# A change to a kernel

A Trainium2 kernel in raw Bass. Each change is traced through the code before it is run; then its result is given, and at the end why.

## The inputs

From the reference program:

~~~python
D_MODEL = 1024
BATCH = 1
SEQ = 512
DEPTH = 2
N_MIXERS = 2
N_Q_HEADS = 16
N_KV_HEADS = 2
HEAD_DIM = 64
QKV_DIM = (N_Q_HEADS + 2 * N_KV_HEADS) * HEAD_DIM
WINDOW = 128
ATTN_BLOCK = 128
N_REL_BUCKETS = 32
REL_MAX_DISTANCE = 128
CONV_DIM = D_MODEL
CONV_WIDTH = 3
N_GROUPS = 4
EXPERTS_PER_GROUP = 8
N_EXPERTS = N_GROUPS * EXPERTS_PER_GROUP
TOP_K_IN_GROUP = 2
EXPERT_FF = 512
MOE_BLOCK = 128
RMS_EPS = 1e-5
N_ATTN_LAYERS = (DEPTH + 1) // 2
N_CONV_LAYERS = DEPTH // 2
kernel_name = "hybrid_swa_shortconv_hmoe"
_drawn_inputs = setup_inputs
def setup_inputs(seed: int = 0) -> dict:
    key = jax.random.key(seed)
    ks = jax.random.split(key, 24)
    f32 = jnp.float32
    nrm = lambda k, shape, s: (jax.random.normal(k, shape, f32) * s)
    D = D_MODEL
    return {
        "x": nrm(ks[0], (BATCH, SEQ, D), 1.0),
        "norm_mix": 1.0 + nrm(ks[1], (DEPTH, D), 0.02),
        "norm_ffn": 1.0 + nrm(ks[2], (DEPTH, D), 0.02),
        "final_norm": 1.0 + nrm(ks[3], (D,), 0.02),
        "rel_bias": nrm(ks[4], (N_REL_BUCKETS, N_Q_HEADS), 0.5),
        "attn_w_qkv": nrm(ks[5], (N_ATTN_LAYERS, D, QKV_DIM), D ** -0.5),
        "attn_b_qkv": nrm(ks[6], (N_ATTN_LAYERS, QKV_DIM), 0.02),
        "attn_w_o": nrm(ks[7], (N_ATTN_LAYERS, N_Q_HEADS * HEAD_DIM, D), (N_Q_HEADS * HEAD_DIM) ** -0.5),
        "attn_b_o": nrm(ks[8], (N_ATTN_LAYERS, D), 0.02),
        "attn_sinks": nrm(ks[9], (N_ATTN_LAYERS, N_Q_HEADS), 1.0),
        "conv_w_in": nrm(ks[10], (N_CONV_LAYERS, D, 3 * CONV_DIM), D ** -0.5),
        "conv_w": nrm(ks[11], (N_CONV_LAYERS, CONV_WIDTH, CONV_DIM), CONV_WIDTH ** -0.5),
        "conv_w_out": nrm(ks[12], (N_CONV_LAYERS, CONV_DIM, D), CONV_DIM ** -0.5),
        "moe_w_group": nrm(ks[13], (DEPTH, D, N_GROUPS), D ** -0.5),
        "moe_b_group": nrm(ks[14], (DEPTH, N_GROUPS), 0.01),
        "moe_w_expert": nrm(ks[15], (DEPTH, D, N_EXPERTS), D ** -0.5),
        "moe_b_expert": nrm(ks[16], (DEPTH, N_EXPERTS), 0.01),
        "moe_w_gate_up": nrm(ks[17], (DEPTH, N_EXPERTS, D, 2 * EXPERT_FF), D ** -0.5),
        "moe_w_down": nrm(ks[18], (DEPTH, N_EXPERTS, EXPERT_FF, D), EXPERT_FF ** -0.5),
    }
def setup_inputs(seed=0):
    import zlib
    import numpy as np
    out = dict(_drawn_inputs(seed))
    spreads = {}
    factors = {}
    for name, (base, spread) in spreads.items():
        noise = np.random.default_rng([zlib.crc32(name.encode()), seed]).standard_normal(out[name].shape)
        drawn = base * np.exp(spread * noise) if base else spread * noise
        out[name] = __import__('jax').numpy.asarray(drawn.astype(out[name].dtype))
    for name, factor in factors.items():
        out[name] = (out[name] * factor).astype(out[name].dtype)
    return out
~~~

## The kernel

This version passes the check below. Parts that the changes do not touch are left out, as marked.

~~~python
from contextlib import ExitStack
import concourse.bass as bass
from concourse import mybir
P = 128
F32 = mybir.dt.float32
I32 = mybir.dt.int32
U32 = mybir.dt.uint32
ALU = mybir.AluOpType
ACT = mybir.ActivationFunctionType
X = mybir.AxisListType.X
BLOCK = 64
BIG_SLOTS = 2
SMALL_SLOTS = 2
RMS_EPS = 1e-5
MASKED = -1e30
PAD = -3e38
WINDOW = 128
BUCKETS = 32
ARENA = 13056
MAX_DIST = 128
def bucket_bounds():
    import math
# ... lines 23 to 29 left out
def build_trunk(nc, x, norm_mix, norm_ffn, final_norm, rel_bias, w_qkv, b_qkv, w_o, b_o, sinks,
                w_in, conv_w, w_out, w_group, b_group, w_expert, b_expert, w_gate_up, w_down, out):
    _, T, D = x.shape
    TT, DT = T // P, D // P
    L, E = w_gate_up.shape[0], w_gate_up.shape[1]
    FF = w_down.shape[2]
    FT = FF // P
    NG = w_group.shape[2]
    EG = E // NG
    H = sinks.shape[1]
    HD = 64
    KV = (w_qkv.shape[2] - H * HD) // (2 * HD)
    HG = H // KV
    NR = NG + E
    ROUNDS = T // BLOCK
    HALF = D // 2
    PAIRS = E // 2
    NONE = 2 * T
    with ExitStack() as ctx:
        def sb(name, shape, dt=F32):
            return ctx.enter_context(nc.sbuf_tensor(name, shape, dt))
        def sem(name):
            return ctx.enter_context(nc.semaphore(name))
        ctx.enter_context(nc.allow_non_contiguous_dma(reason="small parameters, once"))
        big = sb("big", [P, BIG_SLOTS, DT, D])
        small = sb("small", [P, SMALL_SLOTS, FT, D])
        h = sb("h", [P, TT, D])
        xr = sb("xr", [P, TT, D])
        xt = sb("xt", [P, DT, T])
        gain = sb("gain", [P, D])
        arena = sb("arena", [P, ARENA])
        ident = sb("ident", [P, P])
        flip = sb("flip", [P, P])
        upper = sb("upper", [P, P])
        ones = sb("ones", [P, P])
        iota = sb("iota", [P, BLOCK])
        base = sb("base", [P, TT])
        wr = sb("wr", [P, DT, NR])
        br = sb("br", [P, NR])
        logitsT = sb("logitsT", [P, T])
        fold = sb("fold", [P, NR])
        eps = sb("eps", [P, 1])
        ss = sb("ss", [P, TT])
        rstd = sb("rstd", [P, TT])
        rank = sb("rank", [P, TT, E])
        dest = sb("dest", [P, TT, E])
        gate1 = sb("gate1", [P, TT])
        gate2 = sb("gate2", [P, TT])
        fullest = sb("fullest", [P, 1], I32)
        ps = [ctx.enter_context(nc.psum_tensor(f"ps{i}", [P, 512], F32)) for i in range(8)]
        toeplitz = nc.dram_tensor("toeplitz", [H, 3 * P], F32, kind="Internal").ap()
        rows_dram = [nc.dram_tensor(f"rows{l}", [2 * NONE, HALF], F32, kind="Internal").ap() for l in range(L)]
        class Carve:
            def __init__(self):
                self.at = 0
            def __call__(self, *shape):
                n = 1
                for s in shape:
# ... lines 88 to 96 left out
        cut = Carve()
# ... lines 98 to 108 left out
        sums = cut(2, HG)
        sink_e = cut(2, HG)
        rden = cut(2, HG)
        toe = probsT.rearrange("p a b c -> p (a b c)")[:, 0:3 * P]
        relT = probsT.rearrange("p a b c -> p (a b c)")[:, 3 * P:3 * P + BUCKETS]
        bo = o_flat
        bias_rev = scores.rearrange("p a b c -> p (a b c)")
        squared = keys.rearrange("p a b -> p (a b)")
        qT = xr[:].rearrange("p a (b c) -> p (a b) c", c=T)
        cut = Carve()
        c_gate = cut(2, T)
        z = cut(2, T + 2)
        conv = cut(T)
        gated = cut(DT, T)
        cw = cut(3, DT)
        cut = Carve()
        rt = cut(TT, 256)
        before = cut(TT, E)
        sel = cut(TT, 2, BLOCK)
        dcol = cut(TT, 2)
        xg = cut(DT, 2 * BLOCK)
        silu = cut(2, FF)
        hid = cut(2, FF)
        hidT = cut(2, FT, BLOCK)
        y_rows = cut(2, HALF)
        where_f = cut(2)
        where = cut(2).bitcast(I32)
        late = cut(2, 2, D)
        early = xt[:].rearrange("p (a k b) c -> p a k (b c)", a=2, k=2)
        stage = [early[:, 0], early[:, 1], late[:, 0], late[:, 1]]
        assert L == 2 and T == 512 and D == 1024 and HG == 8 and KV == 2
        x_in = [sem(f"x_in{t}") for t in range(TT)]
        rows_done = sem("rows_done")
# ... lines 142 to 150 left out
        router_in = [sem(f"router_in{l}") for l in range(L)]
        attn_in = sem("attn_in")
        rel_in = sem("rel_in")
        conv_in = [sem(f"conv_in{b}") for b in range(2)]
        w_out_in = sem("w_out_in")
        big_in = [sem(f"big_in{s}") for s in range(BIG_SLOTS)]
        small_in = [sem(f"small_in{s}") for s in range(SMALL_SLOTS)]
        h_ready = sem("h_ready")
        squares = sem("squares")
        root_ready = sem("root_ready")
        xr_ready = sem("xr_ready")
        xt_ps = sem("xt_ps")
        keys_ready = sem("keys_ready")
        xt_act = sem("xt_act")
        xt_dve = sem("xt_dve")
        toe_ready = sem("toe_ready")
        toe_out = sem("toe_out")
        bias_in = sem("bias_in")
        flip_ps = sem("flip_ps")
        bias_ready = sem("bias_ready")
        qk_ps = sem("qk_ps")
        qk_ready = sem("qk_ready")
        score_ps = sem("score_ps")
        score_ready = sem("score_ready")
# ... lines 175 to 183 left out
        mix_ps = sem("mix_ps")
        mix_used = sem("mix_used")
        gates_ps = sem("gates_ps")
        c_ready = sem("c_ready")
        conv_ready = sem("conv_ready")
# ... lines 189 to 213 left out
        main = [Stage(f"m{l}") for l in range(L)]
# ... lines 215 to 217 left out
        QUARTERS = 4
        QC = D // QUARTERS
        BIG_EXPERT = [2, 2 + E + QUARTERS + 1]
        BIG_CONV = 2 + E
        SMALL_EXPERT = [1, 1 + E]
        def big_slot(n):
            return n % BIG_SLOTS
        def small_slot(n):
            return n % SMALL_SLOTS
        def big_loaded(eng, n, more=0):
            own = sum(big_slot(m) == big_slot(n) for m in range(BIG_CONV, BIG_CONV + QUARTERS + 1) if m < n)
            eng.wait_ge(big_in[big_slot(n)], 16 * (n // BIG_SLOTS + 1 - own) + 16 * more)
        def small_loaded(eng, n, more=0):
            eng.wait_ge(small_in[small_slot(n)], 16 * (n // SMALL_SLOTS + 1) + 16 * more)
        block = ctx.enter_context(nc.Block())
        @block.sync
        def _(sp):
            def load_big(n, src, dst):
                sp.dma_start(dst, src).then_inc(big_in[big_slot(n)], 16)
            def load_small(n, src, dst):
                sp.dma_start(dst, src).then_inc(small_in[small_slot(n)], 16)
            def load_experts_over(l):
                sp.wait_ge(route_ready, l + 1)
                most = sp.value_load(fullest[0:1, 0:1], min_val=0, max_val=T)
                with sp.If(most > BLOCK):
                    with sp.Fori(1, ROUNDS) as r:
                        with sp.If(most > r * BLOCK):
                            with sp.Fori(0, PAIRS) as i:
                                sp.wait_ge(over[l].selected, r * PAIRS + i + (1 - PAIRS))
                                for j in range(2):
                                    e = bass.ds(i * 2 + j, 1)
                                    sp.dma_start(big[:, j], w_gate_up[l, e, :, :].rearrange(
                                        "a (k p) n -> p (a k) n", p=P)).then_inc(over_in[l], 16)
                                    sp.dma_start(small[:, j], w_down[l, e, :, :].rearrange(
                                        "a (k p) n -> p (a k) n", p=P)).then_inc(over_in[l], 16)
                            sp.wait_ge(over[l].down_done, r * E)
                            sp.sem_inc(sp_mark, 1)
                        with sp.Else():
                            sp.nop()
                        sp.nop()
                    sp.nop()
                with sp.Else():
                    sp.nop()
                sp.nop()
# ... lines 262 to 273 left out
            def load_experts(l, big_free, small_free):
                load_pair(l, [slice(0, 1), slice(1, 2)], big_free, small_free)
                with sp.Fori(1, PAIRS) as i:
                    load_pair(l, [bass.ds(i * 2 + j, 1) for j in range(2)],
                              [(main[l].gu_done, i * 2 - 1 + j) for j in range(2)],
                              [(main[l].down_done, i * 2 - 1 + j) for j in range(2)])
            def load_rows(l):
                sp.wait_ge(rows_done, l + 1)
                for t in range(TT):
                    sp.dma_start(stage[t], rows_dram[l].rearrange("(k t p c) d -> t p k (c d)", k=2, p=P, c=2)[t])\
                        .then_inc(rows_in[t], 16)
# ... lines 285 to 299 left out
            for q in range(QUARTERS):
                n = BIG_CONV + q
                if q == 1:
                    load_rows(0)
                dst = big[:, big_slot(n)].rearrange("p a b -> p (a b)")[:, 0:DT * 3 * QC].rearrange(
                    "p (k g n) -> p k g n", k=DT, g=3)
                if q < BIG_SLOTS:
                    sp.wait_ge(main[0].gu_done, E - BIG_SLOTS + q + 1)
                else:
                    sp.wait_ge(gates_ps, (q - BIG_SLOTS + 1) * QC // P)
                for g in range(3):
                    sp.dma_start(dst[:, :, g, :], w_in[0, :, g * D + q * QC:g * D + (q + 1) * QC]
                                 .rearrange("(k p) n -> p k n", p=P)).then_inc(conv_in[q % 2], 16)
            n = BIG_CONV + QUARTERS
            sp.wait_ge(gates_ps, (QUARTERS - BIG_SLOTS + 1) * QC // P)
            sp.dma_start(big[:, big_slot(n)], w_out[0].rearrange("(k p) n -> p k n", p=P)).then_inc(w_out_in, 16)
            load_experts(1, [(gates_ps, DT), (mix_ps, 4 * TT)],
                         [(main[0].down_done, E - 1), (main[0].down_done, E)])
            load_experts_over(1)
            load_rows(1)
            for t in range(TT):
                sp.wait_ge(xr_ready, 4 * TT + t + 1)
                sp.dma_start(out[0, t * P:(t + 1) * P, :], xr[:, t, :]).then_inc(out_done, 16)
            sp.wait_ge(out_done, 16 * TT)
        @block.gpsimd
        def _(pool):
            nc.gpsimd.memset(ident[:], 0.0).then_inc(pool_step, 1)
# ... lines 327 to 348 left out
            for l in range(L):
                S = main[l]
# ... lines 351 to 373 left out
        def _(act):
            steps = [0]
            def load_gain(i):
                src = [norm_mix[0:1, :], norm_ffn[0:1, :], norm_mix[1:2, :], norm_ffn[1:2, :],
                       final_norm.rearrange("(a d) -> a d", a=1)][i]
                act.dma_start(gain[:], src.to_broadcast([P, D])).then_inc(gain_in, 16)
            def load_router(l):
                act.dma_start(wr[:, :, 0:NG], w_group[l].rearrange("(k p) n -> p k n", p=P)).then_inc(router_in[l], 16)
                act.dma_start(wr[:, :, NG:NR], w_expert[l].rearrange("(k p) n -> p k n", p=P)).then_inc(router_in[l], 16)
                act.dma_start(br[:, 0:NG], b_group[l:l + 1, :].to_broadcast([P, NG])).then_inc(router_in[l], 16)
                act.dma_start(br[:, NG:NR], b_expert[l:l + 1, :].to_broadcast([P, E])).then_inc(router_in[l], 16)
            def root(i, t):
                if i == 0:
                    act.wait_ge(x_in[t], 16)
                elif i % 2 == 1:
                    act.wait_ge(mix_used, TT * (i - 1) + 2 * t + 2)
                else:
                    act.wait_ge(h_ready, TT * (i // 2 - 1) + t + 1)
                nc.scalar.activation(squared, h[:, t, :], ACT.Square, accum_out=ss[:, t:t + 1]).then_inc(squares, 1)
                act.wait_ge(squares, TT * i + t + 1)
                if i > 0:
                    act.wait_ge(xr_ready, TT * (i - 1) + t + 1)
                nc.scalar.activation(rstd[:, t:t + 1], ss[:, t:t + 1], ACT.Sqrt,
                                     bias=eps[:], scale=1.0 / D).then_inc(root_ready, 1)
            def take_turned(i, t):
                act.wait_ge(xt_ps, 8 * i + 2 * t + 1)
                if i == 2 and t == 0:
                    act.wait_ge(h_ready, 2)
                nc.scalar.activation(xt[:, 0:4, t * P:(t + 1) * P],
                                     ps[2 * t % 4][:].rearrange("p (a b) -> p a b", b=P), ACT.Copy).then_inc(xt_act, 1)
            def norm(i):
                for t in range(TT):
                    root(i, t)
                    if t >= 1 and i < 4:
                        take_turned(i, t - 1)
                if i < 4:
                    take_turned(i, TT - 1)
                    act.wait_ge(xr_ready, TT * (i + 1))
                    load_gain(i + 1)
# ... lines 413 to 430 left out
            nc.scalar.activation(keys[HD:P, 0, :], keys[0:HD, 0, :], ACT.Copy)
            nc.scalar.activation(keys[0:HD, 1, :], keys[HD:P, 1, :], ACT.Copy).then_inc(keys_ready, 1)
            def att_exp(u):
                b = u % 2
# ... lines 435 to 442 left out
            def att_turn(u):
                for f in range(4):
                    act.wait_ge(pT_ps, 4 * u + f + 1)
                    nc.scalar.activation(probsT[:, 2 * f:2 * f + 2],
                                         ps[4 + f % 2][:].rearrange("p (a c q) -> p a c q", a=2, c=2),
                                         ACT.Copy).then_inc(pT_ready, 1)
            def att_take_out(n):
                for f in range(2):
                    act.wait_ge(oT_ps, 2 * n + f + 1)
                    nc.scalar.activation(xt[:, 4 * f:4 * f + 4, n * P:(n + 1) * P],
                                         ps[7][:].rearrange("p (a b) -> p a b", b=P), ACT.Copy).then_inc(oT_ready, 1)
            U = TT * KV
            for u in range(U):
# ... lines 456 to 460 left out
            def router(l):
                act.wait_ge(halves_ps, l + 1)
                nc.scalar.activation(logitsT[0:NR, :], ps[4][0:NR, :], ACT.Copy).then_inc(halves_ready, 1)
                act.wait_ge(shift_ready, 2 * l + 1)
                nc.scalar.activation(rt[:, :, 16:20], rt[:, :, 16:20], ACT.Exp).then_inc(exp_ready, 1)
                act.wait_ge(shift_ready, 2 * l + 2)
                nc.scalar.activation(rt[:, :, 20:21], rt[:, :, 20:21], ACT.Exp).then_inc(exp_ready, 1)
# ... lines 468 to 473 left out
            def swish(S, n, j):
                act.wait_ge(S.gu_done, n + 1)
                nc.scalar.activation(silu[BLOCK:P, j, :], ps[2 + j][0:BLOCK, :], ACT.Silu).then_inc(S.silu_ready, 1)
            def take_hidden(S, n, j):
                act.wait_ge(S.turned, n + 1)
                nc.scalar.activation(hidT[:, j], ps[4 + j][:, 0:FT * BLOCK].rearrange("p (a b) -> p a b", a=FT),
                                     ACT.Copy).then_inc(S.hidT_ready, 1)
            def pair(S, i, last=False):
                swish(S, i * 2, 0)
# ... lines 483 to 487 left out
            def experts(l):
                S = main[l]
                take(S, 0)
                with act.Fori(0, PAIRS - 1) as i:
                    pair(S, i)
                pair(S, PAIRS - 1, last=True)
                act.wait_ge(route_ready, l + 1)
                most = act.value_load(fullest[0:1, 0:1], min_val=0, max_val=T)
                with act.If(most > BLOCK):
                    with act.Fori(1, ROUNDS) as r:
                        with act.If(most > r * BLOCK):
                            with act.Fori(0, PAIRS) as i:
                                q = r * PAIRS + i - PAIRS
                                take(over[l], q)
                                pair(over[l], q, last=True)
                        with act.Else():
                            act.nop()
                        act.nop()
                    act.nop()
                with act.Else():
                    act.nop()
            norm(1)
            router(0)
            experts(0)
            norm(2)
            for k in range(3):
                act.dma_start(cw[:, k, :], conv_w[0, k].rearrange("(j p) -> p j", p=P)).then_inc(router_in[1], 16)
            load_router(1)
            for j in range(DT):
                act.wait_ge(gates_ps, j + 1)
                if j >= 2:
                    act.wait_ge(conv_ready, j - 1)
                nc.scalar.activation(c_gate[:, j % 2, :], ps[3 * (j % 2) + 1][:], ACT.Copy).then_inc(c_ready, 1)
            norm(3)
            router(1)
            experts(1)
            norm(4)
        @block.tensor
        def _(pe):
            def turn_tile(i, t):
                pe.wait_ge(xr_ready, TT * i + t + 1)
                for half in range(2):
                    f = 2 * t + half
                    if f >= 4:
                        pe.wait_ge(xt_dve if half else xt_act, TT * i + (f - 4) // 2 + 1)
                    for a in range(4):
                        d = half * 4 + a
                        mm = nc.tensor.transpose(ps[f % 4][:, a * P:(a + 1) * P],
                                                 xr[:, t, d * P:(d + 1) * P], ident[:])
                    mm.then_inc(xt_ps, 1)
                if t == TT - 1:
                    pe.wait_ge(xt_act, TT * (i + 1))
                    pe.wait_ge(xt_dve, TT * (i + 1))
            def turn(i):
                for t in range(TT):
                    turn_tile(i, t)
            pe.wait_ge(consts_ready, 7)
            turn(0)
            wq = big[:, 0]
            wkv = small[:, 0].rearrange("p a b -> p (a b)")[:, 0:DT * 2 * KV * HD].rearrange("p (k n) -> p k n", k=DT)
            big_loaded(pe, 0)
            for j in range(DT):
                bank = 4 + j % 2
                if j >= 2:
                    pe.wait_ge(qk_ready, j - 1)
                for k in range(DT):
                    mm = nc.tensor.matmul(ps[bank][:], wq[:, k, j * P:(j + 1) * P], xt[:, k, :],
                                          start=(k == 0), stop=(k == DT - 1))
                mm.then_inc(qk_ps, 1)
# ... lines 557 to 574 left out
            U = TT * KV
# ... lines 576 to 591 left out
            def att_turn(u):
                n = u // KV
                for f in range(4):
                    pe.wait_ge(probs_ready, HG * u + 2 * f + 2)
                    if 4 * u + f >= 2:
                        pe.wait_ge(pT_ready, 4 * u + f - 1)
                    for a in range(2):
                        for c in range(2):
                            if n == 0 and c == 0:
                                continue
                            mm = nc.tensor.transpose(ps[4 + f % 2][:, (2 * a + c) * P:(2 * a + c + 1) * P],
                                                     scores[:, u % 2, 2 * f + a, c * P:(c + 1) * P], ident[:])
                    mm.then_inc(pT_ps, 1)
            def att_out(u):
                n, g = u // KV, u % KV
                if u >= 1:
                    pe.wait_ge(o_ready, u)
                first = 1 if n == 0 else 0
                for slot in range(HG):
                    if slot % 2 == 0:
                        pe.wait_ge(pT_ready, 4 * u + slot // 2 + 1)
                    hh = slot % 4 * 2 + slot // 4
                    for c in range(first, 2):
                        mm = nc.tensor.matmul(ps[6][:, hh * HD:(hh + 1) * HD], probsT[:, slot, c, :],
                                              values[:, n - 1 + c, g * HD:(g + 1) * HD],
                                              start=(c == first), stop=(c == 1))
                mm.then_inc(o_ps, 1)
            def att_turn_out(n):
                pe.wait_ge(o_ready, KV * (n + 1))
                for f in range(2):
                    if 2 * n + f >= 1:
                        pe.wait_ge(oT_ready, 2 * n + f)
                    for a in range(4):
                        mm = nc.tensor.transpose(ps[7][:, a * P:(a + 1) * P],
                                                 o_flat[:, (4 * f + a) * P:(4 * f + a + 1) * P], ident[:])
                    mm.then_inc(oT_ps, 1)
            pe.wait_ge(qk_ready, DT + 2)
            pe.wait_ge(keys_ready, 1)
            att_scores(0)
            for u in range(U):
                if u + 1 < U:
                    att_scores(u + 1)
                if u % KV == 0 and u >= KV:
                    att_turn_out(u // KV - 1)
                att_turn(u)
                att_out(u)
            att_turn_out(TT - 1)
            def project(first, weights, users, i):
                for t in range(TT):
                    for half in range(2):
                        f = 2 * t + half
                        if f >= 2:
                            pe.wait_ge(mix_used, first + f - 1)
                        for k in range(DT):
                            mm = nc.tensor.matmul(ps[6 + f % 2][:], users[:, k, t * P:(t + 1) * P],
                                                  weights[:, k, half * 512:(half + 1) * 512],
                                                  start=(k == 0), stop=(k == DT - 1))
                        mm.then_inc(mix_ps, 1)
                    if t >= 1:
                        turn_tile(i, t - 1)
                turn_tile(i, TT - 1)
            pe.wait_ge(oT_ready, 2 * TT)
            pe.wait_ge(o_ready, U)
            big_loaded(pe, 1)
            project(0, big[:, 1], xt, 1)
            def router(l):
                pe.wait_ge(router_in[l], 16 * (4 + (3 if l else 0)))
                for k in range(DT // 2):
                    for half in range(2):
                        d = half * DT // 2 + k
                        mm = nc.tensor.matmul(ps[4][half * BLOCK:half * BLOCK + NR, :], wr[:, d, :], xt[:, d, :],
                                              start=(k == 0), stop=(k == DT // 2 - 1))
                mm.then_inc(halves_ps, 1)
                pe.wait_ge(halves_ready, 2 * l + 2)
                for t in range(TT):
                    mm = nc.tensor.matmul(ps[7][:, t * NR:(t + 1) * NR], logitsT[:, t * P:(t + 1) * P], fold[:],
                                          start=True, stop=True)
                mm.then_inc(logits_ps, 1)
                pe.wait_ge(mask_ready, l + 1)
                nc.tensor.matmul(ps[5][:, 0:TT * E], upper[:], rt[:, :, 224:256], start=True, stop=False)
                pe.wait_ge(before_ready, l + 1)
                nc.tensor.matmul(ps[5][:, E:TT * E], ones[:], before[:, 0:TT - 1, :], start=False, stop=True)
                nc.tensor.matmul(ps[5][:, TT * E:(TT + 1) * E], ones[:], before[:, TT - 1, :],
                                 start=True, stop=True).then_inc(rank_ps, 1)
# ... lines 676 to 699 left out
            def down(S, n, j, w):
                pe.wait_ge(S.hidT_ready, n + 1)
                for k in range(FT):
                    for half in range(2):
                        mm = nc.tensor.matmul(ps[6 + j][half * BLOCK:(half + 1) * BLOCK, :], hidT[:, j, k, :],
                                              w[:, k, half * HALF:(half + 1) * HALF],
                                              start=(k == 0), stop=(k == FT - 1))
                mm.then_inc(S.down_done, 1)
            def experts(l):
                S = main[l]
                b0, s0 = BIG_EXPERT[l], SMALL_EXPERT[l]
                gather(S, 0)
                def pair(i, last=False):
                    for j in range(2):
                        big_loaded(pe, b0 + j, i)
                        if j == 0:
                            pe.wait_ge(S.xg_ready, i + 1)
                        gate_up(S, j, big[:, big_slot(b0 + j)])
                    pe.wait_ge(S.where_ready, i + 1)
                    turn_hidden(S, i * 2, 0)
                    small_loaded(pe, s0, i)
                    down(S, i * 2, 0, small[:, small_slot(s0)])
                    if not last:
                        gather(S, i + 1)
                    turn_hidden(S, i * 2 + 1, 1)
                    small_loaded(pe, s0 + 1, i)
                    down(S, i * 2 + 1, 1, small[:, small_slot(s0 + 1)])
                pair(0)
                with pe.Fori(1, PAIRS - 1) as i:
                    pair(i)
                pair(PAIRS - 1, last=True)
                pe.wait_ge(route_ready, l + 1)
                most = pe.value_load(fullest[0:1, 0:1], min_val=0, max_val=T)
                with pe.If(most > BLOCK):
                    with pe.Fori(1, ROUNDS) as r:
                        with pe.If(most > r * BLOCK):
                            with pe.Fori(0, PAIRS) as i:
                                q = r * PAIRS + i - PAIRS
                                gather(over[l], q)
                                pe.wait_ge(over[l].xg_ready, q + 1)
                                pe.wait_ge(over[l].where_ready, q + 1)
                                pe.wait_ge(over_in[l], (r * PAIRS + i + (1 - PAIRS)) * 64)
                                for j in range(2):
                                    gate_up(over[l], j, big[:, j])
                                for j in range(2):
                                    turn_hidden(over[l], q * 2 + j, j)
                                    down(over[l], q * 2 + j, j, small[:, j])
                        with pe.Else():
                            pe.nop()
                        pe.nop()
                    pe.nop()
                with pe.Else():
                    pe.nop()
            router(0)
            experts(0)
            turn(2)
            for j in range(DT):
                q = j * P // QC
                n = BIG_CONV + q
                w = big[:, big_slot(n)].rearrange("p a b -> p (a b)")[:, 0:DT * 3 * QC].rearrange(
                    "p (k g n) -> p k g n", k=DT, g=3)
                c0 = j * P - q * QC
                if c0 == 0:
                    pe.wait_ge(conv_in[q % 2], 16 * 3 * (q // 2 + 1))
                if j >= 2:
                    pe.wait_ge(conv_ready, j - 1)
                for g in range(3):
                    for k in range(DT):
                        mm = nc.tensor.matmul(ps[3 * (j % 2) + g][:], w[:, k, g, c0:c0 + P], xt[:, k, :],
                                              start=(k == 0), stop=(k == DT - 1))
                mm.then_inc(gates_ps, 1)
            pe.wait_ge(conv_ready, DT)
            pe.wait_ge(w_out_in, 16)
            project(2 * TT, big[:, big_slot(BIG_CONV + QUARTERS)], gated, 3)
            router(1)
            experts(1)
        @block.vector
        def _(dve):
            steps = [0]
            V = nc.vector
            def step(ins):
                ins.then_inc(dve_step, 1)
                steps[0] += 1
                dve.wait_ge(dve_step, steps[0])
            def norm_tile(i, t):
                dve.wait_ge(root_ready, TT * i + t + 1)
                step(V.reciprocal(rstd[:, t:t + 1], rstd[:, t:t + 1]))
                if t == 0:
                    dve.wait_ge(gain_in, 16 * (i + 1))
                V.scalar_tensor_tensor(out=xr[:, t, :], in0=h[:, t, :], scalar=rstd[:, t:t + 1],
                                       in1=gain[:], op0=ALU.mult, op1=ALU.mult).then_inc(xr_ready, 1)
            def take_turned(i, t):
                dve.wait_ge(xt_ps, 8 * i + 2 * t + 2)
                V.tensor_copy(xt[:, 4:8, t * P:(t + 1) * P],
                              ps[(2 * t + 1) % 4][:].rearrange("p (a b) -> p a b", b=P)).then_inc(xt_dve, 1)
            def norm(i, produce, ahead=False):
                if ahead:
                    produce(0)
                for t in range(TT):
                    if not ahead:
                        produce(t)
                    elif t + 1 < TT:
                        produce(t + 1)
                    norm_tile(i, t)
                    if t >= 1 and i < 4:
                        take_turned(i, t - 1)
                if i < 4:
                    take_turned(i, TT - 1)
# ... lines 808 to 817 left out
            for j in range(DT):
                dve.wait_ge(qk_ps, j + 1)
                V.tensor_scalar(qT[:, j, :], ps[4 + j % 2][:], bq[:, j:j + 1], HD ** -0.5,
                                ALU.add, ALU.mult).then_inc(qk_ready, 1)
            for f in range(8):
                dve.wait_ge(flip_ps, f + 1)
# ... lines 824 to 837 left out
            U = TT * KV
# ... lines 839 to 874 left out
            def add_mix(l):
                def add(t):
                    for half in range(2):
                        f = 2 * t + half
                        dve.wait_ge(mix_ps, 2 * TT * l + f + 1)
                        hs = h[:, t, half * HALF:(half + 1) * HALF]
                        V.tensor_tensor(hs, ps[6 + f % 2][:], hs, ALU.add).then_inc(mix_used, 1)
                    dve.wait_ge(mix_used, 2 * TT * l + 2 * t + 2)
                return add
            def add_rows(l):
                def add(t):
                    dve.wait_ge(rows_in[t], 16 * (l + 1))
                    step(V.scalar_tensor_tensor(out=h[:, t, :], in0=stage[t][:, 0, :], scalar=gate1[:, t:t + 1],
                                                in1=h[:, t, :], op0=ALU.mult, op1=ALU.add))
                    V.scalar_tensor_tensor(out=h[:, t, :], in0=stage[t][:, 1, :], scalar=gate2[:, t:t + 1],
                                           in1=h[:, t, :], op0=ALU.mult, op1=ALU.add).then_inc(h_ready, 1)
                    dve.wait_ge(h_ready, TT * l + t + 1)
                return add
            def router(l):
# ... lines 894 to 919 left out
                V.tensor_tensor(eg, lg[:, :, 0:NG], gm[:, :, 0:1].to_broadcast([P, TT, NG]),
                                ALU.subtract).then_inc(shift_ready, 1)
                dve.wait_ge(shift_ready, 2 * l + 1)
                step(V.tensor_copy(gi, idx[:, :, 0:1]))
# ... lines 924 to 936 left out
                for t in range(TT):
                    V.max_index(idx[:, t, :], em[:, t, :], ig[:, t, :])
                V.tensor_tensor(p2, em[:, :, 1:2], em[:, :, 0:1], ALU.subtract).then_inc(shift_ready, 1)
                dve.wait_ge(shift_ready, 2 * l + 2)
                step(V.tensor_copy(rt[:, :, 29:31], idx[:, :, 0:2]))
# ... lines 942 to 987 left out
            def take_rows(S, n, i, j, free=None):
                dve.wait_ge(S.down_done, n + 1)
                if j == 0:
                    dve.wait_ge(S.where_ready, i + 1)
# ... lines 992 to 996 left out
            def experts(l):
                S = main[l]
                find_rows(S, 0)
                def pair(i, free, last=False):
                    if not last:
                        select(S, bass.ds(i * 2 + 2, 2))
                    hidden(S, i * 2, 0)
                    hidden(S, i * 2 + 1, 1)
                    take_rows(S, i * 2, i, 0, free)
                    if not last:
                        find_rows(S, i + 1, i + 1)
                    take_rows(S, i * 2 + 1, i, 1)
                pair(0, None)
                with dve.Fori(1, PAIRS - 1) as i:
                    pair(i, i * 16)
                pair(PAIRS - 1, (PAIRS - 1) * 16, last=True)
                dve.wait_ge(route_ready, l + 1)
                most = dve.value_load(fullest[0:1, 0:1], min_val=0, max_val=T)
                with dve.If(most > BLOCK):
                    for j in range(2):
                        dve.wait_ge(S.scattered[j], 16 * PAIRS)
                    with dve.Fori(1, ROUNDS) as r:
                        with dve.If(most > r * BLOCK):
                            V.tensor_scalar(rank[:], rank[:], -float(BLOCK), None, ALU.add).then_inc(round_ready[l], 1)
                            dve.wait_ge(round_ready[l], r)
                            dve.sem_inc(dve_mark, 1)
                            with dve.Fori(0, PAIRS) as i:
                                q = r * PAIRS + i - PAIRS
                                select(over[l], bass.ds(i * 2, 2))
                                find_rows(over[l], q)
                                hidden(over[l], q * 2, 0)
                                hidden(over[l], q * 2 + 1, 1)
                                take_rows(over[l], q * 2, q, 0)
                                take_rows(over[l], q * 2 + 1, q, 1)
                                for j in range(2):
                                    dve.wait_ge(over[l].scattered[j], (q + 1) * 16)
                        with dve.Else():
                            dve.nop()
                        dve.nop()
                    dve.nop()
                with dve.Else():
                    dve.nop()
            norm(1, add_mix(0))
            router(0)
            experts(0)
            norm(2, add_rows(0), ahead=True)
            for b in range(2):
                ins = V.memset(z[:, b, 0:2], 0.0)
            step(ins)
            dve.wait_ge(router_in[1], 16 * 7)
            for j in range(DT):
                b = j % 2
                dve.wait_ge(gates_ps, j + 1)
                dve.wait_ge(c_ready, j + 1)
                step(V.tensor_tensor(z[:, b, 2:T + 2], c_gate[:, b, :], ps[3 * b + 2][:], ALU.mult))
                step(V.tensor_scalar(conv, z[:, b, 0:T], cw[:, 0, j:j + 1], None, ALU.mult))
                for k in (1, 2):
                    step(V.scalar_tensor_tensor(out=conv, in0=z[:, b, k:T + k], scalar=cw[:, k, j:j + 1],
                                                in1=conv, op0=ALU.mult, op1=ALU.add))
                V.tensor_tensor(gated[:, j, :], conv, ps[3 * b][:], ALU.mult).then_inc(conv_ready, 1)
                dve.wait_ge(conv_ready, j + 1)
            norm(3, add_mix(1))
            router(1)
            experts(1)
            norm(4, add_rows(1), ahead=True)
_INS = ['x', 'norm_mix', 'norm_ffn', 'final_norm', 'rel_bias', 'attn_w_qkv', 'attn_b_qkv', 'attn_w_o',
        'attn_b_o', 'attn_sinks', 'conv_w_in', 'conv_w', 'conv_w_out', 'moe_w_group', 'moe_b_group',
        'moe_w_expert', 'moe_b_expert', 'moe_w_gate_up', 'moe_w_down']
_OUT = ((1, 512, 1024), 'float32')
def kernel(**inputs):
    import numpy as _np
    import concourse.bacc as _bacc
    from concourse import mybir as _mybir
    from concourse.bass_utils import run_bass_kernel_spmd as _run
    nc = _bacc.Bacc("TRN2", target_bir_lowering=False, num_devices=1)
    arrays, args = {}, []
    for name in _INS:
        a = _np.ascontiguousarray(inputs[name])
        arrays[f"in_{name}_dram"] = a
        args.append(nc.dram_tensor(f"in_{name}_dram", a.shape, _mybir.dt.from_np(a.dtype), kind="ExternalInput").ap())
    args.append(nc.dram_tensor("out_dram", _OUT[0], _mybir.dt.from_np(_np.dtype(_OUT[1])), kind="ExternalOutput").ap())
# ... lines 1078 to 1081 left out
~~~

## The check

Each version is built for the chip and then run in the instruction-level simulator with its race detector on. The run must end, and the outputs must be finite and agree with the reference within bounds. A version can fail by a data race, a semaphore race, a deadlock, NaN or inf, wrong values, a read of memory that it has not written, or a refusal by the build. The simulator fills memory that was never written with NaN and refuses most reads of bytes that still belong to an earlier tile. The race detector takes semaphore waits and drains, with what follows from them, as order. Queue order serves between TensorE's matmuls and transposes, except in the row-tile case below; on another engine it does not order a compute instruction's write after an earlier compute instruction's read, whatever the distance. It also counts as data races, when nothing orders them, two engines on one PSUM bank and 32-partition quadrant, reads included; two matmuls from different row tiles of one tiling mode into one bank and quadrant; and two Pool instructions in which different Q7 cores both read or both write the same 16 partitions, the cores being counted from each operand's start partition. A wait on an engine's compute instruction covers its earlier compute instructions. Most reads of SBUF or PSUM bytes last written under another tensor's name are refused, padding included.

## Change 1, to the kernel above

~~~diff
--- before.py
+++ after.py
@@ -2,6 +2,7 @@
 import concourse.bass as bass
 from concourse import mybir
 P = 128
+F32R = mybir.dt.float32r
 F32 = mybir.dt.float32
 I32 = mybir.dt.int32
 U32 = mybir.dt.uint32
@@ -51,13 +52,17 @@
         def sem(name):
             return ctx.enter_context(nc.semaphore(name))
         ctx.enter_context(nc.allow_non_contiguous_dma(reason="small parameters, once"))
-        big = sb("big", [P, BIG_SLOTS, DT, D])
-        small = sb("small", [P, SMALL_SLOTS, FT, D])
+        shared = {"big": [P, BIG_SLOTS, DT, D],
+                  "small": [P, SMALL_SLOTS, FT, D],
+                  "xr": [P, TT, D],
+                  "xt": [P, DT, T],
+                  "arena": [P, ARENA]}
+        with ExitStack() as first:
+            plain = {k: first.enter_context(nc.sbuf_tensor(k, shape, F32)) for k, shape in shared.items()}
+        rounded = {k: sb(k + "_parts", shape, F32R) for k, shape in shared.items()}
+        big, small, xr, xt, arena = (plain[k] for k in shared)
         h = sb("h", [P, TT, D])
-        xr = sb("xr", [P, TT, D])
-        xt = sb("xt", [P, DT, T])
         gain = sb("gain", [P, D])
-        arena = sb("arena", [P, ARENA])
         ident = sb("ident", [P, P])
         flip = sb("flip", [P, P])
         upper = sb("upper", [P, P])
@@ -115,11 +120,16 @@
         bias_rev = scores.rearrange("p a b c -> p (a b c)")
         squared = keys.rearrange("p a b -> p (a b)")
         qT = xr[:].rearrange("p a (b c) -> p (a b) c", c=T)
+        def parts(a):
+            return bass.AP(tensor=rounded[a.tensor.name], offset=a.offset, ap=[list(x) for x in a.ap])
+        xt_low = xr[:].rearrange("p t (d c) -> p d t c", c=P)
+        spare = small[:].rearrange("p s a b -> p (s a b)")
         cut = Carve()
         c_gate = cut(2, T)
         z = cut(2, T + 2)
         conv = cut(T)
         gated = cut(DT, T)
+        gated_low = cut(DT, T)
         cw = cut(3, DT)
         cut = Carve()
         rt = cut(TT, 256)
@@ -157,12 +167,15 @@
         small_in = [sem(f"small_in{s}") for s in range(SMALL_SLOTS)]
         h_ready = sem("h_ready")
         squares = sem("squares")
+        xt_high = sem("xt_high")
+        w_high = sem("w_high")
+        w_split = sem("w_split")
         root_ready = sem("root_ready")
         xr_ready = sem("xr_ready")
         xt_ps = sem("xt_ps")
         keys_ready = sem("keys_ready")
-        xt_act = sem("xt_act")
-        xt_dve = sem("xt_dve")
+        xt_even = sem("xt_even")
+        xt_odd = sem("xt_odd")
         toe_ready = sem("toe_ready")
         toe_out = sem("toe_out")
         bias_in = sem("bias_in")
@@ -229,6 +242,18 @@
             eng.wait_ge(big_in[big_slot(n)], 16 * (n // BIG_SLOTS + 1 - own) + 16 * more)
         def small_loaded(eng, n, more=0):
             eng.wait_ge(small_in[small_slot(n)], 16 * (n // SMALL_SLOTS + 1) + 16 * more)
+        CONV_W = DT * 3 * P
+        def conv_weights(j):
+            q = j * P // QC
+            w = big[:, big_slot(BIG_CONV + q)].rearrange("p a b -> p (a b)")[:, 0:DT * 3 * QC].rearrange(
+                "p (a n) -> p a n", n=QC)[:, :, j * P - q * QC:(j + 1) * P - q * QC]
+            return w, spare[:, j % 2 * CONV_W:(j % 2 + 1) * CONV_W].rearrange("p (a n) -> p a n", n=P)
+        def out_weights(k):
+            at = 2 * CONV_W + k * D if k < 2 else (k - 2) * D
+            return big[:, big_slot(BIG_CONV + QUARTERS), k, :], spare[:, at:at + D]
+        def out_weights_wait(eng, k):
+            if k >= 2:
+                eng.wait_ge(gates_ps, DT - 1 if k < 5 else DT)
         block = ctx.enter_context(nc.Block())
         @block.sync
         def _(sp):
@@ -314,7 +339,7 @@
             sp.wait_ge(gates_ps, (QUARTERS - BIG_SLOTS + 1) * QC // P)
             sp.dma_start(big[:, big_slot(n)], w_out[0].rearrange("(k p) n -> p k n", p=P)).then_inc(w_out_in, 16)
             load_experts(1, [(gates_ps, DT), (mix_ps, 4 * TT)],
-                         [(main[0].down_done, E - 1), (main[0].down_done, E)])
+                         [(mix_ps, 4 * TT), (mix_ps, 4 * TT)])
             load_experts_over(1)
             load_rows(1)
             for t in range(TT):
@@ -396,11 +421,18 @@
                 nc.scalar.activation(rstd[:, t:t + 1], ss[:, t:t + 1], ACT.Sqrt,
                                      bias=eps[:], scale=1.0 / D).then_inc(root_ready, 1)
             def take_turned(i, t):
+                if i == 2:
+                    if t == 0:
+                        act.wait_ge(h_ready, 2)
+                    for half in range(2):
+                        act.wait_ge(xt_ps, 8 * i + 2 * t + half + 1)
+                        nc.scalar.activation(parts(xt[:, 4 * half:4 * half + 4, t * P:(t + 1) * P]),
+                                             ps[(2 * t + half) % 4][:].rearrange("p (a b) -> p a b", b=P), ACT.Copy)\
+                            .then_inc(xt_high, 1)
+                    return
                 act.wait_ge(xt_ps, 8 * i + 2 * t + 1)
-                if i == 2 and t == 0:
-                    act.wait_ge(h_ready, 2)
                 nc.scalar.activation(xt[:, 0:4, t * P:(t + 1) * P],
-                                     ps[2 * t % 4][:].rearrange("p (a b) -> p a b", b=P), ACT.Copy).then_inc(xt_act, 1)
+                                     ps[2 * t % 4][:].rearrange("p (a b) -> p a b", b=P), ACT.Copy).then_inc(xt_even, 1)
             def norm(i):
                 for t in range(TT):
                     root(i, t)
@@ -509,15 +541,39 @@
             norm(1)
             router(0)
             experts(0)
+            def split_conv(j):
+                if j * P % QC == 0:
+                    q = j * P // QC
+                    act.wait_ge(conv_in[q % 2], 16 * 3 * (q // 2 + 1))
+                if j >= 2:
+                    act.wait_ge(gates_ps, j - 1)
+                else:
+                    act.wait_ge(rows_done, 1)
+                w, high = conv_weights(j)
+                nc.scalar.activation(parts(high), w, ACT.Copy).then_inc(w_high, 1)
+            def split_out(ks):
+                for k in ks:
+                    out_weights_wait(act, k)
+                    w, high = out_weights(k)
+                    nc.scalar.activation(parts(high), w, ACT.Copy).then_inc(w_high, 1)
+            split_conv(0)
             norm(2)
             for k in range(3):
                 act.dma_start(cw[:, k, :], conv_w[0, k].rearrange("(j p) -> p j", p=P)).then_inc(router_in[1], 16)
             load_router(1)
+            split_conv(1)
             for j in range(DT):
                 act.wait_ge(gates_ps, j + 1)
                 if j >= 2:
                     act.wait_ge(conv_ready, j - 1)
                 nc.scalar.activation(c_gate[:, j % 2, :], ps[3 * (j % 2) + 1][:], ACT.Copy).then_inc(c_ready, 1)
+                if j + 2 < DT:
+                    split_conv(j + 2)
+                if j == DT - 2:
+                    act.wait_ge(w_out_in, 16)
+                    split_out(range(5))
+                if j == DT - 1:
+                    split_out(range(5, DT))
             norm(3)
             router(1)
             experts(1)
@@ -529,15 +585,15 @@
                 for half in range(2):
                     f = 2 * t + half
                     if f >= 4:
-                        pe.wait_ge(xt_dve if half else xt_act, TT * i + (f - 4) // 2 + 1)
+                        pe.wait_ge(xt_odd if half else xt_even, TT * i + (f - 4) // 2 + 1)
                     for a in range(4):
                         d = half * 4 + a
                         mm = nc.tensor.transpose(ps[f % 4][:, a * P:(a + 1) * P],
                                                  xr[:, t, d * P:(d + 1) * P], ident[:])
                     mm.then_inc(xt_ps, 1)
                 if t == TT - 1:
-                    pe.wait_ge(xt_act, TT * (i + 1))
-                    pe.wait_ge(xt_dve, TT * (i + 1))
+                    pe.wait_ge(xt_even, TT * (i + 1))
+                    pe.wait_ge(xt_odd, TT * (i + 1))
             def turn(i):
                 for t in range(TT):
                     turn_tile(i, t)
@@ -636,24 +692,32 @@
                 att_turn(u)
                 att_out(u)
             att_turn_out(TT - 1)
-            def project(first, weights, users, i):
-                for t in range(TT):
-                    for half in range(2):
-                        f = 2 * t + half
-                        if f >= 2:
-                            pe.wait_ge(mix_used, first + f - 1)
-                        for k in range(DT):
-                            mm = nc.tensor.matmul(ps[6 + f % 2][:], users[:, k, t * P:(t + 1) * P],
-                                                  weights[:, k, half * 512:(half + 1) * 512],
-                                                  start=(k == 0), stop=(k == DT - 1))
-                        mm.then_inc(mix_ps, 1)
+            def split_product(bank, left, left_low, right, right_low, start, stop):
+                for a, b in ((left, right), (left, right_low), (left_low, right)):
+                    mm = nc.tensor.matmul(bank, parts(a), parts(b), start=start and a is left and b is right,
+                                          stop=stop and a is left_low)
+                return mm
+            def project(first, i, product):
+                for t in range(TT):
+                    for ks in ([range(5), range(5, DT)] if t == 0 else [range(DT)]):
+                        for half in range(2):
+                            f = 2 * t + half
+                            if f >= 2:
+                                pe.wait_ge(mix_used, first + f - 1)
+                            for k in ks:
+                                mm = product(ps[6 + f % 2][:], t, half, k)
+                            if k == DT - 1:
+                                mm.then_inc(mix_ps, 1)
                     if t >= 1:
                         turn_tile(i, t - 1)
                 turn_tile(i, TT - 1)
             pe.wait_ge(oT_ready, 2 * TT)
             pe.wait_ge(o_ready, U)
             big_loaded(pe, 1)
-            project(0, big[:, 1], xt, 1)
+            def attention_product(bank, t, half, k):
+                return nc.tensor.matmul(bank, xt[:, k, t * P:(t + 1) * P], big[:, 1, k, half * HALF:(half + 1) * HALF],
+                                        start=(k == 0), stop=(k == DT - 1))
+            project(0, 1, attention_product)
             def router(l):
                 pe.wait_ge(router_in[l], 16 * (4 + (3 if l else 0)))
                 for k in range(DT // 2):
@@ -754,23 +818,25 @@
             experts(0)
             turn(2)
             for j in range(DT):
-                q = j * P // QC
-                n = BIG_CONV + q
-                w = big[:, big_slot(n)].rearrange("p a b -> p (a b)")[:, 0:DT * 3 * QC].rearrange(
-                    "p (k g n) -> p k g n", k=DT, g=3)
-                c0 = j * P - q * QC
-                if c0 == 0:
-                    pe.wait_ge(conv_in[q % 2], 16 * 3 * (q // 2 + 1))
+                w, high = conv_weights(j)
+                pe.wait_ge(w_split, j + 1)
                 if j >= 2:
                     pe.wait_ge(conv_ready, j - 1)
                 for g in range(3):
                     for k in range(DT):
-                        mm = nc.tensor.matmul(ps[3 * (j % 2) + g][:], w[:, k, g, c0:c0 + P], xt[:, k, :],
-                                              start=(k == 0), stop=(k == DT - 1))
+                        mm = split_product(ps[3 * (j % 2) + g][:], high[:, 3 * k + g, :], w[:, 3 * k + g, :],
+                                           xt[:, k, :], xt_low[:, k], k == 0, k == DT - 1)
                 mm.then_inc(gates_ps, 1)
+            def conv_product(bank, t, half, k):
+                if t == 0 and half == 0:
+                    pe.wait_ge(w_split, DT + k + 1)
+                w, high = out_weights(k)
+                cols = slice(half * HALF, (half + 1) * HALF)
+                rows = slice(t * P, (t + 1) * P)
+                return split_product(bank, gated[:, k, rows], gated_low[:, k, rows], high[:, cols], w[:, cols],
+                                     k == 0, k == DT - 1)
             pe.wait_ge(conv_ready, DT)
-            pe.wait_ge(w_out_in, 16)
-            project(2 * TT, big[:, big_slot(BIG_CONV + QUARTERS)], gated, 3)
+            project(2 * TT, 3, conv_product)
             router(1)
             experts(1)
         @block.vector
@@ -789,9 +855,17 @@
                 V.scalar_tensor_tensor(out=xr[:, t, :], in0=h[:, t, :], scalar=rstd[:, t:t + 1],
                                        in1=gain[:], op0=ALU.mult, op1=ALU.mult).then_inc(xr_ready, 1)
             def take_turned(i, t):
+                if i == 2:
+                    for half in range(2):
+                        dve.wait_ge(xt_high, 2 * t + half + 1)
+                        ds = slice(4 * half, 4 * half + 4)
+                        V.tensor_tensor(parts(xt_low[:, ds, t]), ps[(2 * t + half) % 4][:].rearrange(
+                            "p (a b) -> p a b", b=P), parts(xt[:, ds, t * P:(t + 1) * P]), ALU.subtract)\
+                            .then_inc(xt_odd if half else xt_even, 1)
+                    return
                 dve.wait_ge(xt_ps, 8 * i + 2 * t + 2)
                 V.tensor_copy(xt[:, 4:8, t * P:(t + 1) * P],
-                              ps[(2 * t + 1) % 4][:].rearrange("p (a b) -> p a b", b=P)).then_inc(xt_dve, 1)
+                              ps[(2 * t + 1) % 4][:].rearrange("p (a b) -> p a b", b=P)).then_inc(xt_odd, 1)
             def norm(i, produce, ahead=False):
                 if ahead:
                     produce(0)
@@ -1039,7 +1113,12 @@
             norm(1, add_mix(0))
             router(0)
             experts(0)
+            def split_low(n, w, high):
+                dve.wait_ge(w_high, n + 1)
+                V.tensor_tensor(parts(w), w, parts(high), ALU.subtract).then_inc(w_split, 1)
+            split_low(0, *conv_weights(0))
             norm(2, add_rows(0), ahead=True)
+            split_low(1, *conv_weights(1))
             for b in range(2):
                 ins = V.memset(z[:, b, 0:2], 0.0)
             step(ins)
@@ -1053,8 +1132,14 @@
                 for k in (1, 2):
                     step(V.scalar_tensor_tensor(out=conv, in0=z[:, b, k:T + k], scalar=cw[:, k, j:j + 1],
                                                 in1=conv, op0=ALU.mult, op1=ALU.add))
-                V.tensor_tensor(gated[:, j, :], conv, ps[3 * b][:], ALU.mult).then_inc(conv_ready, 1)
+                step(V.tensor_tensor(conv, conv, ps[3 * b][:], ALU.mult))
+                step(V.tensor_copy(parts(gated[:, j, :]), conv))
+                V.tensor_tensor(parts(gated_low[:, j, :]), conv, parts(gated[:, j, :]), ALU.subtract).then_inc(conv_ready, 1)
                 dve.wait_ge(conv_ready, j + 1)
+                if j + 2 < DT:
+                    split_low(j + 2, *conv_weights(j + 2))
+                for k in (range(5) if j == DT - 2 else range(5, DT) if j == DT - 1 else []):
+                    split_low(DT + k, *out_weights(k))
             norm(3, add_mix(1))
             router(1)
             experts(1)
~~~

### Trace

1. Hunks in order.
   - `F32R` is added. `big`, `small`, `xr`, `xt`, `arena` are allocated, released, and allocated again as float32r under `_parts` names.
   - `parts()` is added, with `xt_low` over `xr`, `spare` over `small`, and `gated_low` in the arena; `cw` moves.
   - Semaphores `xt_high`, `w_high`, `w_split` are new; `xt_act`/`xt_dve` become `xt_even`/`xt_odd`.
   - `conv_weights`, `out_weights` and `out_weights_wait` are added. Layer 1 small loads now wait on `mix_ps`.
   - ACT's and DVE's `take_turned(2)` change. `split_conv`, `split_out` and `split_low` are added.
   - PE gets `split_product`, and `project` splits tile 0 into two k ranges. The conv loop and `gated` become two-part.

2. Do the aliases coincide? The `first` stack closes before `rounded` allocates. Order, shapes and 4-byte size are equal, so a stack allocator gives equal addresses, and the SBUF total is unchanged. `rounded` is keyed by "big" and so on, which are the plain tensors' names, so `parts` finds its entry.

3. Arena space. Second layout: `c_gate` 0–1024, `z` to 2052 (2·514=1028), `conv` to 2564, `gated` to 6660, `gated_low` to 10756, `cw` to 10780; that is below 13056. MoE layout: `rt` 1024, `before` 1152, `sel` 1664, `dcol` 1672, `xg` 2696, `silu` 3720, `hid` 4744, `hidT` 5256, `y_rows` 6280, `where` 6284, `late` 10380. `gated_low` overlaps `late`, which `add_rows(0)` read. DVE itself waited `h_ready` for each tile before writing, so order exists.

4. Does `squared` (over `keys`) hit `gated_low` during norm(3)? ACT writes `squared` while PE still reads later tiles. The `keys` offset is in omitted lines. From the passing code, `keys` cannot overlap `gated` (2564–6660) in norm(3) or `late` (6284–10380) in norm(2). It therefore lies inside 0–2564 or above 10380. Only a start between 10380 and 10756 would collide now, and the printed lines do not show that.

5. Turning for i=2. ACT waits `h_ready` 2, so stages 0 and 1 in `xt` are consumed, then copies bank 0 after `xt_ps` 17 and bank 1 after 18, incrementing `xt_high` to 1 and 2. DVE waits `xt_high` 2t+half+1 and only then reads that bank, so the two engines do not share it at once. PE at f=4 waits `xt_even` 4·2+0+1=9, which is DVE's increment for t=0 half 0. At t=3 it waits 12 on both. Each semaphore gains exactly 4 per norm.

6. Can ACT's and DVE's increments of `xt_even` mix? ACT's i=1 increments reach 8, and PE waits for 8 before turn(2). DVE's four follow PE's transposes through `xt_ps` and `xt_high`. PE waits 12 before conv, and ACT's i=3 increments follow later transposes. Ordered.

7. DVE writes `xt_low[:, ds, t]` over `xr[:, t]`. Its readers are PE transposes of that half, finished at `xt_ps`. For t=0 half 0 only columns 0–511 are written while half 1 may still be read; those are disjoint. Norm(3) rewrites `xr` only after `mix_ps`, later than every conv matmul. The ordering holds.

8. First split. ACT waits `conv_in[0]` 48 and `rows_done` 1. SP issues q=0 before `load_rows(0)`, after `gu_done` 31, so nothing circular. `rows_done` already guards reading all scattered rows, hence after the down products using `small`; its increment is omitted. DVE waits `w_high` 1, writes `parts(w)` in place and raises `w_split` to 1.

9. Conv trips.
   - j=0: PE waits `w_split` 1. ACT then copies `c_gate` and runs `split_conv(2)`: `conv_in[1]` 48, `gates_ps` 1, buffer 0, whose j=0 reader is done.
   - j=4, split in trip 2: `conv_in[0]` 96. SP's q=2 load waited `gates_ps` 2, which implies both j=0 and j=1 splits and reads ended.
   - j=7, split in trip 5: `gates_ps` 6, buffer 1. DVE does `split_low(7)` in trip 5, giving `w_split` 8, so PE proceeds.
   
   DVE and PE touch other 128-column halves of the 256-column runs, disjoint bytes.

10. Out weights. `CONV_W`=3072. k=0,1 lie at 6144 and 7168, ending exactly at 8192, the size of `small`. k=2..4 fill 0–3072, buffer 0, last read at j=6: wait `gates_ps` 7. k=5..7 fill 3072–6144: wait 8. `w_out` lands in slot 0 (38%2) after `gates_ps` 6, when q=2's reads ended. ACT waits `w_out_in` 16. `w_high` reaches 13 after trip 6 and 16 after trip 7; DVE waits DT+k+1, 9 to 16. No cycle: PE's j=7 needs only `w_split` 8 and `conv_ready` 6.

11. Project. For t=0 it runs k 0–4 in banks 6 and 7, then k 5–7 in each. The groups use separate banks, so, as the Trainium skill's PSUM page puts it, a start clears written bits only in its own bank. `mix_ps` increments only when k ends at 7: 8 per project. In `split_product` the identity tests start only on high·high and stop only on low·high. The tuple passes the same objects, so `is` holds. The attention project computes the same sums as before.

12. Operands. `xt_low[:, k]` is [128,4,128] against a 2-D bank of 512; the passing `rt[:, :, 224:256]` has the same form of moving operand. Every matmul float32r operand was written through `parts`: `high` and `xt` by ACT, `w`, `xt_low`, `gated` and `gated_low` by DVE. DVE subtracts take at most one PSUM input, and writes go to SBUF.

13. Gated chain. `conv` is multiplied in place under `step`, then `parts(gated)` under `step`, then the low part increments `conv_ready`. Bank 3b is read before that, so PE's j+2 wait still covers it.

14. Name ownership afterwards. ACT and DVE read `w` as `big`, last written by DMA for those columns. Norm(3) rewrites all of `xr` and `xt` under plain names. Small slots reload after `mix_ps` 16, big slot 1 after `gates_ps` 8, slot 0 after `mix_ps` 16: all readers ended. Arena layer 1 buffers over `gated` are `xg`, `silu`, `hid` and so on; some writers (`take`, `hidden`, `take_rows`) are partly or wholly omitted, so complete rewriting is not shown line by line. Printed ones, `silu[BLOCK:P]` and `hidT`, are written before use.

15. Values. High plus low keeps nearly fp32 precision, with only low·low dropped. `cw` at 10756 lies past `late`; its DMA is awaited by `router_in[1]` 112, unchanged.

16. Weighing: no printed line gives a fault. The riskiest new access is ACT's write of `parts(high)` for out weights over buffers PE reads, closed by `eng.wait_ge(gates_ps, DT - 1 if k < 5 else DT)`. Remaining doubt: the unseen `keys` offset against `gated_low`, and a stale-name read in the layer 1 arena. The forecast is a pass.

Verdict before the run: it passes the check (chance of passing: 77 in 100).

### Result

The version passed the check.

## Why change 1 passed

A near version read memory that it had not written, or went out of bounds:

~~~text
RuntimeError: Attempt to read data for sbuf tensor small (id: 7) accessed memory that's potentially conflicting with
  - small_parts (line 51, 
~~~

From that version to this one:

~~~diff
--- before.py
+++ after.py
@@ -861,5 +861,5 @@
                         ds = slice(4 * half, 4 * half + 4)
                         V.tensor_tensor(parts(xt_low[:, ds, t]), ps[(2 * t + half) % 4][:].rearrange(
-                            "p (a b) -> p a b", b=P), xt[:, ds, t * P:(t + 1) * P], ALU.subtract)\
+                            "p (a b) -> p a b", b=P), parts(xt[:, ds, t * P:(t + 1) * P]), ALU.subtract)\
                             .then_inc(xt_odd if half else xt_even, 1)
                     return
@@ -1116,5 +1116,5 @@
             def split_low(n, w, high):
                 dve.wait_ge(w_high, n + 1)
-                V.tensor_tensor(parts(w), w, high, ALU.subtract).then_inc(w_split, 1)
+                V.tensor_tensor(parts(w), w, parts(high), ALU.subtract).then_inc(w_split, 1)
             split_low(0, *conv_weights(0))
             norm(2, add_rows(0), ahead=True)
@@ -1135,5 +1135,5 @@
                 step(V.tensor_tensor(conv, conv, ps[3 * b][:], ALU.mult))
                 step(V.tensor_copy(parts(gated[:, j, :]), conv))
-                V.tensor_tensor(parts(gated_low[:, j, :]), conv, gated[:, j, :], ALU.subtract).then_inc(conv_ready, 1)
+                V.tensor_tensor(parts(gated_low[:, j, :]), conv, parts(gated[:, j, :]), ALU.subtract).then_inc(conv_ready, 1)
                 dve.wait_ge(conv_ready, j + 1)
                 if j + 2 < DT:
~~~

The easiest place to break is the name under which DVE reads back what was just rounded. `big`, `small`, `xr`, `xt` and `arena` each have a second name over the same bytes, and the check refuses most reads of bytes last written under another tensor's name.

ACT writes the high weights with `nc.scalar.activation(parts(high), w, ACT.Copy)`, so those bytes belong to `small_parts`. The near version subtracted plain `high`. The message names exactly that pair, `small` against `small_parts`. The likely first reader is `split_low(0, *conv_weights(0))`, which precedes `norm(2)`.

This version reads `parts(high)`. The same rule covers `parts(xt[:, ds, t * P:(t + 1) * P])`, which ACT wrote through `parts`, and `parts(gated[:, j, :])`, which the preceding `tensor_copy` wrote. No run shows those two failing alone. The plain `w` is right: those columns were last written by DMA into `big`, and only afterwards does DVE write `parts(w)`.

Order also holds. `spare` is 8192 elements wide. `out_weights` puts k=0,1 at 6144 to 8192, k=2..4 over buffer 0 after `gates_ps` 7, and k=5..7 over buffer 1 after 8. `w_high` and `w_split` each reach 16. In the turning, DVE reads a bank only after `xt_high`, so it never meets ACT there.

On a chip. No chip run of this version is shown, and a pass in the simulator leaves that open.

The trace in hindsight. The forecast was right. The orders were closed by steps 5, 7, 9 and 10, whose counts recompute. The real risk was met only in part: step 12 checked the names of matmul operands and step 14 that of `w`, but no step checked the names under which DVE reads `high`, `xt` and `gated`; those are the reads in which the near version differs, and its message shows the failure in `small`, which is `high`. Step 4 rested on the unprinted offset of `keys`, step 8 on the unprinted increment of `rows_done`, and step 14 on partly omitted layer 1 writers. The pass settles these doubts for the simulator's check only, as it does the aliasing of addresses in step 2.

To carry over. When a change gives the same SBUF bytes a second tensor name, list for every read, elementwise inputs as well as matmul operands, the name of the last writer of those bytes, and compare it with the name read.
